# A change to a kernel

A Trainium2 kernel in raw Bass. Each change is traced through the code before it is run; then its result is given, and at the end why.

## The inputs

From the reference program:

~~~python
D_MODEL = 1024
BATCH = 1
SEQ = 512
DEPTH = 2
CTX_LEN = 256
GRID_W = 64
HEAD_DIM = 64
N_HEADS_A = 8
N_KV_A = 2
N_HEADS_B = 8
N_KV_B = 2
WINDOW = 128
BLOCK = 128
D_FF = -(-8 * D_MODEL // (3 * 256)) * 256
ROPE_THETA = 10000.0
NORM_EPS = 1e-6
NEG_INF = -1e30
Q_A = N_HEADS_A * HEAD_DIM
KV_A = N_KV_A * HEAD_DIM
Q_B = N_HEADS_B * HEAD_DIM
KV_B = N_KV_B * HEAD_DIM
IN_SIZES = (Q_A, KV_A, KV_A, Q_B, KV_B, KV_B, D_MODEL, D_MODEL)
IN_COLS = Q_A + 2 * KV_A + Q_B + 2 * KV_B + 2 * D_MODEL
ROPE_BASE = 10000.0
RW_HEADS = 4
RW_HEAD_DIM = 64
RW_DIM = RW_HEADS * RW_HEAD_DIM
RW_DECAY_RANK = 32
RW_A_RANK = 32
RW_V_RANK = 32
RW_GATE_RANK = 64
RW_GN_EPS = 64e-5
RW_IN = 3 * RW_DIM + RW_DECAY_RANK + RW_A_RANK + RW_GATE_RANK
RET_HEADS = 4
RET_HEAD_DIM = 64
RET_DIM = RET_HEADS * RET_HEAD_DIM
RET_CHUNK = 128
RET_IN = 4 * RET_DIM
MLA_HEADS = 8
MLA_NOPE = 64
MLA_ROPE = 32
MLA_V = 64
MLA_Q_RANK = 384
MLA_KV_RANK = 256
MLA_DIM = MLA_HEADS * MLA_V
ATTN_BLOCK = 128
def setup_inputs(seed=0):
    out = dict(first_inputs(seed))
    for name, value in second_inputs(seed + 1).items():
        if name != "x":
            out[name + "_2"] = value
    return out
def setup_inputs(seed=0):
    import zlib
    import numpy as np
    out = dict(_drawn_inputs(seed))
    spreads = {}
    factors = {'b_ada': 2.802,
     'norm1_g': 8.0,
     'norm2_g': 4.044,
     'q_norm_g': 8.0,
     'k_norm_g': 8.0,
     'sink_a': 8.0,
     'rw_w2_2': 3.706,
     'rw_a0_2': 3.879,
     'rw_k_k_2': 3.875,
     'rw_gn_w_2': 2.873,
     'rw_gn_b_2': 8.0,
     'rw_v0_2': 200.0,
     'mla_q_norm_2': 7.486,
     'mla_kv_norm_2': 4.463,
     'rw_v1_2': 8.0,
     'rw_v2_2': 8.0}
    for name, (base, spread) in spreads.items():
        noise = np.random.default_rng([zlib.crc32(name.encode()), seed]).standard_normal(out[name].shape)
        drawn = base * np.exp(spread * noise) if base else spread * noise
        out[name] = jnp.asarray(drawn.astype(out[name].dtype))
    for name, factor in factors.items():
        out[name] = (out[name] * factor).astype(out[name].dtype)
    return out
~~~

## The kernel

This version passes the check below. Parts that the changes do not touch are left out, as marked.

~~~python
from contextlib import ExitStack
import numpy as np
# ... lines 3 to 8 stand in the diff
AX_X = mybir.AxisListType.X
P = 128
D = 1024
KD = D // P
S = 512
C = 256
T = S + C
DEPTH = 2
HD = 64
HEADS = 8
GRID_W = 64
BLOCK = 128
DFF = 2816
KF = DFF // P
EPS = 1e-6
# ... lines 24 to 30 stand in the diff
RET_DIM, RET_HEADS = 256, 4
RW_HEADS = 4
RET_SCALE = HD ** -0.5
CHUNK = 64
Q_RANK, KV_RANK, NOPE, ROPE = 384, 256, 64, 32
Z2_R, Z2_K, Z2_V, Z2_L, Z2_RQ, Z2_RK, Z2_RV, Z2_RG, Z2_QL, Z2_KVL, Z2_KR = 0, 2, 4, 6, 7, 9, 11, 13, 15, 18, 20
Z2_TILES = 21
THETA = 10000.0
def col_units(w):
    k, n = w.shape
    kt = k // P
# ... lines 42 to 48 left out
    at = 0
# ... lines 50 to 55 left out
def weight_stream(a):
    out = []
    order = head_order()
    for l in range(DEPTH):
# ... lines 60 to 64 left out
        gate, up = col_units(a["w_ffn_gate"][l]), col_units(a["w_ffn_up"][l])
        out.append(np.stack([gate, up], axis=1).reshape(-1, P, UNIT))
        out.append(col_units(a["w_ffn_down"][l]))
    for l in range(DEPTH):
# ... lines 69 to 81 left out
        for part in range(2):
# ... lines 83 to 85 left out
        gate, up = col_units(a["w_gate_up_2"][l][:, :DFF]), col_units(a["w_gate_up_2"][l][:, DFF:])
        out.append(np.stack([gate, up], axis=1).reshape(-1, P, UNIT))
# ... lines 88 to 91 left out
def small_params(a):
    twice = lambda v: np.concatenate([v, v])[:, None]
    rows = lambda v: np.broadcast_to(v[None, :], (P, v.shape[0]))
    parts = {"final1": columns(a["final_norm_g"]), "final2": columns(a["final_norm_2"])}
# ... lines 96 to 121 left out
    before = i[:, None] < i[None, :]
# ... lines 123 to 138 left out
    before = i[:, None] < i[None, :]
# ... lines 140 to 160 left out
def pack(parts):
    at, where, rows = 0, {}, []
    for name, m in parts.items():
        where[name] = (at, m.shape[1])
        at += m.shape[1]
        rows.append(np.asarray(m, np.float32))
    return np.ascontiguousarray(np.concatenate(rows, axis=1)), where
class Count:
    def __init__(self, sem):
        self.sem, self.base = sem, 0
    def at(self, n):
        return self.base + n
class Chain:
    def __init__(self, sem):
        self.sem, self.base, self.step, self.loop = sem, 0, 0, None
    def link(self, engine, ins):
# ... lines 177 to 179 left out
        engine.wait_ge(self.sem, value if self.loop is None else self.loop + value)
    def enter(self, i, per):
        self.base, self.step = self.base + self.step, 0
        self.loop, self.per = i * per, per
    def leave(self, times):
        assert self.step == self.per, (self.step, self.per)
        self.base, self.step, self.loop = self.base + times * self.per, 0, None
# ... lines 187 to 193 stand in the diff
            if chain:
                chain.enter(i, g.body * links)
            for c in range(g.body):
                emit(i * g.body + c, c, i)
        if chain:
            chain.leave(g.turns)
    for t in range(g.turns * g.body, g.tiles):
# ... lines 201 to 230 stand in the diff
        values_in = count("values_in")
        left_v = count("left_psum_v")
        left_s = count("left_psum_s")
        act_ready = count("act_ready")
# ... lines 235 to 240 left out
        chain_v, chain_s, chain_g = chain("chain_v"), chain("chain_s"), chain("chain_g")
        z = arena[:, :].rearrange("p (n t) -> p n t", t=T)
        hidL = arena[:, 0:KF * S].rearrange("p (n t) -> p n t", t=S)
        hidC = arena[:, KF * S:KF * T].rearrange("p (n t) -> p n t", t=C)
        def col(name, n=0, w=1):
            at, _ = where[name]
            return small[:, at + n:at + n + w]
        def con(name):
            at, n = where1[name]
# ... lines 250 to 256 stand in the diff
            def load(u, c, i):
# ... lines 258 to 264 stand in the diff
            if turns:
                with sync.Fori(0, turns) as i:
                    for c in range(RING):
                        load(sync.snap(i * RING + (first + c)), c, i)
            for c in range(turns * RING, n):
                load(first + c, c, None)
            stream["sent"] = max(first, upto)
# ... lines 272 to 281 stand in the diff
                if i is not None or left_s.base:
                    pe.wait_ge(left_s.sem, t + (left_s.base - 1) if g.on_scalar else left_s.base)
# ... lines 284 to 311 stand in the diff
                sync.dma_start(small[:, :], dram["small"]).then_inc(params_in.sem, 16)
                sync.dma_start(const[:, :], dram["const1"]).then_inc(params_in.sem, 16)
                sync.dma_start(csil[:, :, :], dram["cond"]).then_inc(params_in.sem, 16)
                sync.dma_start(xL[:, :, :], dram["x"]).then_inc(params_in.sem, 16)
                sync.dma_start(xC[:, :, :], dram["ctx"]).then_inc(params_in.sem, 16)
# ... lines 317 to 319 left out
            def _(dve):
                dve.memset(eps[:, 0:1], EPS).then_inc(left_v.sem, 1)
                dve.memset(eps[:, 1:2], 64e-5).then_inc(left_v.sem, 1)
            @block.scalar
            def _(act):
                act.wait_ge(params_in.sem, 80)
                act.activation(csil[:, :, :], csil[:, :, :], ACT.Silu).then_inc(left_s.sem, 1)
# ... lines 327 to 333 stand in the diff
                    load_units(sync, stream["used"] + g.tiles + RING)
                @block.tensor
                def _(pe):
                    u0 = stream["used"]
                    def emit(t, c, i):
                        wait_unit(pe, u0 + c, 1, i)
# ... lines 340 to 350 stand in the diff
                    chain_v.link(dve, ins)
                    for n, name in enumerate(("g1", "g2")):
                        for s in range(2):
                            at = 24 * n + KD
# ... lines 355 to 357 left out
            stream["used"] += g.tiles
# ... lines 359 to 363 left out
        def norm(segs, gain_of, shift_of=None):
            n_seg, total = len(segs), sum(s[1] for s in segs)
            with nc.Block() as block:
                @block.scalar
                def _(act):
# ... lines 369 to 374 left out
                    act.wait_ge(pe_ready.sem, pe_ready.at(KD))
# ... lines 376 to 392 left out
                def _(dve):
                    dve.wait_ge(act_ready.sem, act_ready.at(KD + 1))
# ... lines 395 to 400 left out
            act_ready.base += KD + 1
            pe_ready.base += KD
            vec_ready.base += KD
# ... lines 404 to 413 stand in the diff
                    for g in gemms:
                        gemm_tensor(pe, g)
                        finish_gemm(g)
# ... lines 417 to 432 stand in the diff
                wait_tile(dve, g, t)
                dve.tensor_copy(g.zL[:, bass.ds(t + g.z0, 1), 0:S].rearrange("p a t -> p (a t)"),
                                bank(4 * (c % 2))).then_inc(left_v.sem, 1)
            def scalar(self, act, g, t, c):
                if g.on_scalar:
                    wait_tile(act, g, t)
                    act.activation(z[:, bass.ds(t + g.z0, 1), S:T].rearrange("p a t -> p (a t)"),
                                   bank(4 * (c % 2) + 1, C), ACT.Copy).then_inc(left_s.sem, 1)
# ... lines 441 to 447 stand in the diff
        def heads_norm_rope(l):
            both = l == 0
            copies = [(v, n) for v in range(2) for n in range(T // P)]
            normed = [(Z_KB, "kg", 0, T)] + [(Z_QB + j, "qg", 0, T if both else S) for j in range(4)]
            turned = [Z_KA] + [Z_QA + j for j in range(4)] + [Z_KB] + [Z_QB + j for j in range(4)]
            with nc.Block() as block:
# ... lines 454 to 479 left out
                def _(act):
                    def square(m):
# ... lines 482 to 484 left out
                        act.activation(work[:, m % 2, a:b], z[:, tile, a:b], ACT.Square).then_inc(act_ready.sem, 1)
                    for m, (v, n) in enumerate(copies):
                        act.wait_ge(values_in.sem, values_in.at(m + 1))
                        act.activation(vtok[:, n, v * P:v * P + P], bank(4 + m % 2, P),
                                       ACT.Copy).then_inc(left_s.sem, 1)
                    square(0)
                    square(1)
                    for m, (tile, g, a, b) in enumerate(normed):
# ... lines 493 to 496 left out
                        act.activation(rstd[:, m % 2, a:b], ps[:, at:at + b - a], ACT.Sqrt,
                                       bias=eps[:, 0:1]).then_inc(act_second.sem, 1)
# ... lines 499 to 501 left out
                def _(dve):
# ... lines 503 to 508 left out
                    for m, tile in enumerate(turned):
# ... lines 510 to 512 left out
                        dve.tensor_tensor(tmp[:, m % 2, 0:S], bank(4 + m % 2), con("sin1"), ALU.mult).then_inc(left_v.sem, 1)
                @block.gpsimd
                def _(pool):
                    for m, tile in enumerate(turned):
# ... lines 517 to 519 left out
                        pool.tensor_tensor(z[:, tile, 0:S], z[:, tile, 0:S], tmp[:, m % 2, 0:S],
                                           ALU.add).then_inc(pool_ready.sem, 1)
# ... lines 522 to 532 left out
        def attention(tasks, scale):
            n = len(tasks)
            T_AT, O_AT = 2048, 2048 + 896
            with nc.Block() as block:
# ... lines 537 to 567 left out
                def _(dve):
                    for i in range(n + 3):
# ... lines 570 to 574 left out
                        if i < n:
                            t, b, st = tasks[i], (i % 2) * 1024, stat[:, i % 4, :]
                            dve.wait_ge(scores_in.sem, scores_in.at(i + 1))
                            for at, mask in t["masks"]:
                                part = ps[:, b + at:b + at + P]
# ... lines 580 to 598 left out
                def _(act):
                    for i in range(n + 1):
# ... lines 601 to 610 left out
                        if 0 <= i - 1 < n:
# ... lines 612 to 616 left out
                            act.activation(tmp[:, j % 2, 0:t["keys"]], ps[:, b:b + t["keys"]], ACT.Copy).then_inc(turned_out.sem, 1)
# ... lines 618 to 642 left out
                                      "values": [v_of(0, m) for m in ctx_tiles + near], "base": base,
# ... lines 644 to 653 left out
                                          "values": [v_of(branch, m) for m in ctx_tiles],
                                          "y": hC[row, 4 * branch + pair, n * P:n * P + P]})
            return tasks
        class Merge:
            links, beside = 1, True
            def scalar(self, act, g, t, c):
                width = S + C * (len(g.segs) - 1)
                for z0 in (Z_GA, Z_GB):
                    gate = z[:, bass.ds(t + z0, 1), 0:width].rearrange("p a t -> p (a t)")
                    ins = act.activation(gate, gate, ACT.Sigmoid)
                ins.then_inc(act_ready.sem, 1)
            def vector(self, dve, g, t, c):
                wait_tile(dve, g, t)
# ... lines 667 to 673 stand in the diff
                chain_v.link(dve, ins)
                width = S + C * (len(g.segs) - 1)
                gate = z[:, bass.ds(t + Z_GA, 1), 0:width].rearrange("p a t -> p (a t)")
                dve.tensor_tensor(gate, gate, tmp[:, 0, 0:width], ALU.add).then_inc(left_v.sem, 1)
        class Residual:
            links, scalar = 0, None
            def __init__(self, gate):
# ... lines 681 to 687 stand in the diff
                ins.then_inc(left_v.sem, 1)
        class Swiglu:
            links, beside = 0, False
# ... lines 691 to 713 stand in the diff
            norm(segs1(True), lambda k, s: gain[:, 0, k, s:s + 1], lambda k, s: mod[:, k, s:s + 1])
# ... lines 715 to 730 stand in the diff
        v_first = hC[:, 0:4, :].rearrange("p (a b) t -> p a (b t)", a=2)
        def con2(name):
            at, n = where2[name]
            return arena[:, CONST2 + at:CONST2 + at + n]
# ... lines 735 to 739 left out
        def trig_tables():
# ... lines 741 to 747 left out
            turns, red = tmp[:, 1, 0:S], rstd[:, 1, 0:S]
            with nc.Block() as block:
                @block.sync
                def _(sync):
                    sync.dma_start(arena[:, CONST2:], dram["const2"]).then_inc(params_in.sem, 16)
# ... lines 753 to 783 left out
        def rwkv_prepare(l):
# ... lines 785 to 788 left out
            u0 = stream["used"]
            slot = u0 % RING
            slot2 = (u0 + 1) % RING
            with nc.Block() as block:
# ... lines 793 to 796 left out
                def _(pe):
                    wait_unit(pe, u0)
                    pe.wait_ge(low_in.sem, low_in.at(1))
                    for n in range(6):
                        mm = pe.matmul(bank(n), ring[:, slot, n * P:n * P + P], z2[:, Z2_L, :], start=True, stop=True)
                    if l > 0:
                        pe.wait_ge(shifted.sem, shifted.at(3))
# ... lines 804 to 810 stand in the diff
                        pe.wait_ge(low_out.sem, low_out.at(1))
# ... lines 812 to 818 stand in the diff
                        mm = pe.matmul(bank(2 + n), con("sum_head"), t0[:, n, :], start=True, stop=True)
                    mm.then_inc(kk_sum.sem, 1)
# ... lines 821 to 825 left out
                def _(act):
                    act.wait_ge(shifted.sem, shifted.at(1))
# ... lines 828 to 834 stand in the diff
                    if l > 0:
                        act.activation(rstd[0:RW_V, 0, 0:S], ps[0:RW_V, 6 * BANK:7 * BANK], ACT.Copy).then_inc(v_in.sem, 1)
                    for n in range(2):
                        ins = act.activation(W_A[:, n, :], bank(2 + n), ACT.Sigmoid, bias=col(f"a0{l}", n))
                    ins.then_inc(low_out.sem, 1)
                    for n in range(2):
# ... lines 841 to 847 stand in the diff
                        ins.then_inc(v_out.sem, 1)
                    act.wait_ge(kk_root.sem, kk_root.at(1))
                    act.activation(t0, W_KK, ACT.Square).then_inc(kk_sq.sem, 1)
                    act.wait_ge(kk_root.sem, kk_root.at(2))
                    act.activation(rstd[:, :, 0:S], rstd[:, :, 0:S], ACT.Sqrt).then_inc(kk_sq.sem, 1)
# ... lines 853 to 856 left out
                def _(dve):
                    link = lambda ins: chain_v.link(dve, ins)
                    for m, tile in enumerate(order):
# ... lines 860 to 862 left out
                        dve.scalar_tensor_tensor(x, d, col(f"mu{l}", tile), x, ALU.mult,
                                                 ALU.add).then_inc(shifted.sem, 1)
# ... lines 865 to 894 left out
                    dve.tensor_tensor(t0, W_L, W_LW, ALU.subtract).then_inc(expo_in.sem, 2)
# ... lines 896 to 904 left out
                    for n in range(2):
                        by_chunk = W_L[:, n, :].rearrange("p (c t) -> p c t", t=CHUNK)
                        end = by_chunk[:, :, CHUNK - 1:CHUNK].to_broadcast([P, S // CHUNK, CHUNK])
# ... lines 908 to 914 left out
                    link(dve.tensor_tensor(K, K, t1, ALU.mult))
            stream["used"] += n_units_here
# ... lines 917 to 924 stand in the diff
            "rhs_in", "rhs_out", "sa_in", "sa_out", "state_in", "state_out"))
        def rwkv_scan(l):
            tiles = S // P
# ... lines 928 to 934 left out
            part = square(tmp[:, 0, 0:512])
# ... lines 936 to 950 left out
            with nc.Block() as block:
                @block.tensor
                def _(pe):
                    def products(n, a, half, left, right):
# ... lines 955 to 960 left out
                    def matrices(n, step):
                        if step == 0:
# ... lines 963 to 966 left out
                            products(n, 0, 1, alpha, beta).then_inc(prod_in.sem, 1)
                            products(n, 2, 0, kappa, alpha)
                            products(n, 2, 1, beta, rho).then_inc(prod_in.sem, 1)
                            pe.wait_ge(prod_out.sem, prod_out.at(3 * n + 1))
                            products(n, 0, 0, kappa, rho).then_inc(prod_in.sem, 1)
# ... lines 972 to 1061 left out
                def _(pool):
                    for n in range(tiles):
                        pool.wait_ge(prod_out.sem, prod_out.at(3 * n + 1))
                        for step in range(1, 6):
                            done = 5 * n + step
                            last = 5 * n if step < 3 else done - 2
# ... lines 1068 to 1214 left out
        def rotate(tiles, rows, rot, cos, sin, block_after=None):
# ... lines 1216 to 1241 left out
        def retention(l):
# ... lines 1243 to 1246 left out
            squares, root, gate = work[:, :, 0:S], rstd[:, :, 0:S], z2[:, Z2_RG:Z2_RG + 2, :]
            y = tmp[:, :, 0:S]
            with nc.Block() as block:
# ... lines 1250 to 1282 left out
                def _(act):
                    act.activation(gate, gate, ACT.Silu)
                    for m in range(S // P):
                        act.wait_ge(ret_v.sem, ret_v.at(m + 1))
                        act.activation(v_t[:, m, :], bank(6 + m % 2, 2 * P), ACT.Copy).then_inc(ret_vout.sem, 1)
# ... lines 1288 to 1291 left out
                    act.activation(root, ps[:, 0:2 * BANK].rearrange("p (a t) -> p a t", a=2), ACT.Sqrt,
                                   bias=eps[:, 0:1]).then_inc(ret_end.sem, 1)
# ... lines 1294 to 1313 left out
        def latents(l):
            groups = [(Z2_QL, Q_RANK, "qn"), (Z2_KVL, KV_RANK, "kvn")]
            with nc.Block() as block:
                @block.scalar
                def _(act):
# ... lines 1319 to 1322 left out
                    for m, (tile, rank, g) in enumerate(groups):
                        act.wait_ge(lat_sum.sem, lat_sum.at(m + 1))
                        act.activation(rstd[:, m, 0:S], bank(m), ACT.Sqrt, bias=eps[:, 0:1], scale=D / rank).then_inc(lat_root.sem, 1)
# ... lines 1326 to 1350 left out
        def up_projections(l):
            u0 = stream["used"]
            QK = NOPE + ROPE
            last = {HEADS - 1: 3, 2 * HEADS - 1: 4, 2 * HEADS + S // P - 1: 5}
            n_tiles = 2 * HEADS + S // P
            def tile_bank(n, rows=P):
# ... lines 1357 to 1363 stand in the diff
                if n < HEADS:
                    return engine_copy(q_m[0:QK, n, :], tile_bank(n, QK))
# ... lines 1366 to 1368 left out
            with nc.Block() as block:
# ... lines 1370 to 1373 left out
                def _(pe):
                    for n in range(n_tiles):
                        if n >= 8:
                            pe.wait_ge((up_out_v, up_out_s)[n % 2].sem, (up_out_v, up_out_s)[n % 2].at((n - 8) // 2 + 1))
                        if n == 0:
                            for k in range(3):
                                wait_unit(pe, u0 + k)
                        if n == HEADS:
                            wait_unit(pe, u0 + 3)
                        if n == 2 * HEADS:
                            wait_unit(pe, u0 + 4)
                        for k in range(3 if n < HEADS else 2):
# ... lines 1386 to 1388 left out
                            elif n < 2 * HEADS:
                                at = 512 * k + NOPE * (n - HEADS)
                                mm = pe.matmul(tile_bank(n, NOPE), ring[:, (u0 + 3) % RING, at:at + NOPE],
                                               z2[:, Z2_KVL + k, :], start=(k == 0), stop=(k == 1))
                            else:
                                m = n - 2 * HEADS
# ... lines 1395 to 1403 stand in the diff
                def _(dve):
                    for n in range(0, n_tiles, 2):
# ... lines 1406 to 1408 left out
                def _(act):
                    for n in range(1, n_tiles, 2):
                        wait_up(act, n)
                        take(n, lambda out, src: act.activation(out, src, ACT.Copy)).then_inc(up_out_s.sem, 1)
# ... lines 1413 to 1416 left out
        def mla(l):
# ... lines 1418 to 1421 left out
            with nc.Block() as block:
# ... lines 1423 to 1427 left out
                def _(act):
                    act.activation(k_m[NOPE:QK, HEADS // 2:HEADS, :], shared, ACT.Copy).then_inc(spread.sem, 1)
# ... lines 1430 to 1440 left out
        L = [(0, S, xL, hL, 0)]
        trig_tables()
        params_in.base += 32
        trig_in.base += 4
# ... lines 1445 to 1451 stand in the diff
            rwkv_scan(l)
# ... lines 1453 to 1459 stand in the diff
        with nc.Block() as block:
            @block.sync
            def _(sync):
                sync.dma_start(dram["out"], xL[:, :, :]).then_inc(out_sent.sem, 16)
# ... lines 1464 to 1482 left out
def kernel(**inputs):
    import concourse.bacc as bacc
    from concourse.bass_utils import run_bass_kernel_spmd
    arrays, where, where1, where2 = laid_out(inputs)
# ... lines 1487 to 1490 left out
~~~

## The check

Each version is built for the chip and then run in the instruction-level simulator with its race detector on. The run must end, and the outputs must be finite and agree with the reference within bounds. A version can fail by a data race, a semaphore race, a deadlock, NaN or inf, wrong values, a read of memory that it has not written, or a refusal by the build. The simulator fills memory that was never written with NaN and refuses most reads of bytes that still belong to an earlier tile.

## Change 1, to the kernel above

~~~diff
--- before.py
+++ after.py
@@ -3,6 +3,7 @@
 import concourse.bass as bass
 from concourse import mybir
 F32 = mybir.dt.float32
+F32R = mybir.dt.float32r
 I32 = mybir.dt.int32
 ALU = mybir.AluOpType
 ACT = mybir.ActivationFunctionType
@@ -24,7 +25,8 @@
 NEG = -1e30
 BANK = 512
 UNIT = 1024
-RING = 6
+RING = 4
+SPLIT = 2
 Z_KA, Z_VA, Z_KB, Z_VB, Z_QA, Z_QB, Z_GA, Z_GB = 0, 1, 2, 3, 4, 8, 12, 20
 Z_TILES = 28
 RW_DIM, RW_DECAY, RW_A, RW_V, RW_GATE = 256, 32, 32, 32, 64
@@ -187,7 +189,7 @@
 class Gemm:
     def __init__(self, tiles, body, units, parts, segs):
         self.tiles, self.body, self.units, self.parts, self.segs = tiles, body, units, parts, segs
-        self.turns = tiles // body if tiles // body >= 2 else 0
+        self.turns = (tiles - 2) // body if (tiles - 2) // body >= 2 else 0
 def for_tiles(engine, g, emit, chain=None, links=0):
     if g.turns:
         with engine.Fori(0, g.turns) as i:
@@ -201,30 +203,48 @@
         emit(t, t, None)
 def build(nc, dram, where, where1, where2, n_units):
     with ExitStack() as ctx:
-        def sb(name, shape, dt=F32):
-            return ctx.enter_context(nc.sbuf_tensor(name, shape, dt))
         def count(name):
             return Count(ctx.enter_context(nc.semaphore(name)))
         def chain(name):
             return Chain(ctx.enter_context(nc.semaphore(name)))
-        ring = sb("ring", [P, RING, UNIT])
-        xL, xC = sb("xL", [P, KD, S]), sb("xC", [P, KD, C])
-        hL, hC = sb("hL", [P, KD, S]), sb("hC", [P, KD, C])
-        arena = sb("arena", [P, Z_TILES * T])
-        small = sb("small", [P, sum(n for _, n in where.values())])
-        const = sb("const", [P, sum(n for _, n in where1.values())])
-        mod = sb("mod", [P, 48, 2])
-        gain = sb("gain", [P, 2, KD, 2])
-        csil = sb("csil", [P, KD, 2])
-        eps = sb("eps", [P, 2])
-        work = sb("work", [P, 2, T])
-        rstd = sb("rstd", [P, 2, T])
-        tmp = sb("tmp", [P, 2, T])
-        vtok = sb("vtok", [P, T // P, 2 * P])
-        stat = sb("stat", [P, 4, 8])
+        place = {"end": (nc.sbuf_base + 31) // 32 * 32}
+        def at(name, shape, offset=None, dt=F32):
+            if offset is None:
+                offset = place["end"]
+                place["end"] += -(-4 * int(np.prod(shape[1:])) // 32) * 32
+            return nc.alloc_sbuf_tensor_at(name, shape, dt, offset=offset, align_bytes=32), offset
+        ring, _ = at("ring", [P, RING, UNIT])
+        xL, _ = at("xL", [P, KD, S])
+        xC, _ = at("xC", [P, KD, C])
+        hL, h_at = at("hL", [P, KD, S])
+        hC, _ = at("hC", [P, KD, C])
+        low, _ = at("low", [P, KD * T], h_at, F32R)
+        high, high_at = at("high", [P, KD * T], None, F32R)
+        arena, arena_at = at("arena", [P, Z_TILES * T])
+        arena_r, _ = at("arena_r", [P, Z_TILES * T], arena_at, F32R)
+        small, _ = at("small", [P, sum(n for _, n in where.values())])
+        const, _ = at("const", [P, sum(n for _, n in where1.values())])
+        mod, _ = at("mod", [P, 48, 2])
+        gain, _ = at("gain", [P, 2, KD, 2])
+        csil, _ = at("csil", [P, KD, 2])
+        eps, _ = at("eps", [P, 2])
+        stat, _ = at("stat", [P, 4, 8])
+        decay_end, _ = at("decay_end", [P, 2, S // CHUNK])
+        tmp, _ = at("tmp", [P, 2, T])
+        work, work_at = at("work", [P, 2, T])
+        rstd, _ = at("rstd", [P, 2, T])
+        vtok, _ = at("vtok", [P, T // P, 2 * P])
+        w_high, _ = at("w_high", [P, SPLIT, UNIT], work_at, F32R)
+        w_low, w_low_at = at("w_low", [P, SPLIT, UNIT], work_at + 4 * SPLIT * UNIT, F32R)
+        assert w_low_at + 4 * SPLIT * UNIT <= place["end"] <= nc.sbuf_usable_end
+        state, _ = at("state", [P, 2, P], high_at)
         ps = ctx.enter_context(nc.psum_tensor("ps", [P, 8 * BANK], F32))
         landed = [count(f"unit_landed{n}") for n in range(RING)]
-        unit_used = count("unit_used")
+        unit_free = count("unit_free")
+        unit_high = count("unit_high")
+        split_used = count("split_used")
+        high_ready = count("high_ready")
+        low_ready = count("low_ready")
         params_in = count("params_in")
         out_sent = count("out_sent")
         consts_set = count("consts_set")
@@ -250,7 +270,7 @@
             return const[:, at:at + n]
         def bank(n, w=BANK):
             return ps[:, n * BANK:n * BANK + w]
-        stream = {"used": 0, "sent": 0}
+        stream = {"used": 0, "sent": 0, "split": 0}
         def load_units(sync, upto):
             first, upto = stream["sent"], min(upto, n_units)
             weights = dram["weights"]
@@ -258,7 +278,7 @@
                 slot = (first + c) % RING
                 src = weights[bass.ds(u, 1)].rearrange("a p c -> (a p) c") if i is not None else weights[u]
                 if i is not None or u >= RING:
-                    sync.wait_ge(unit_used.sem, u - RING + 1)
+                    sync.wait_ge(unit_free.sem, u - RING + 1)
                 sync.dma_start(ring[:, slot, :], src).then_inc(landed[slot].sem, 16)
             n = upto - first
             turns = n // RING if first >= RING and n // RING >= 2 else 0
@@ -272,10 +292,39 @@
         def wait_unit(pe, u, turns=0, i=None):
             value = 16 * (u // RING + 1)
             pe.wait_ge(landed[u % RING].sem, value if i is None else i * (16 * turns) + value)
+        def split_unit(act, dve, v, u, c, i, turns):
+            slot, place = (stream["split"] + c) % SPLIT, (stream["used"] + c) % RING
+            if act:
+                wait_unit(act, stream["used"] + c, turns, i)
+                if i is not None or stream["split"] + c >= SPLIT:
+                    act.wait_ge(split_used.sem, v + (stream["split"] + 1 - SPLIT))
+                act.activation(w_high[:, slot, :], ring[:, place, :], ACT.Copy).then_inc(unit_high.sem, 1)
+            if dve:
+                dve.wait_ge(unit_high.sem, v + (stream["split"] + 1))
+                dve.tensor_tensor(w_low[:, slot, :], ring[:, place, :], w_high[:, slot, :].bitcast(F32),
+                                  ALU.subtract).then_inc(unit_free.sem, 1)
+        def split_first(act, dve, gemms):
+            tiles = gemms[0].split
+            for k, parts in enumerate(tiles):
+                if k in (0, 4):
+                    split_unit(act, dve, k // 4, k // 4, k // 4, None, 0)
+                for src, hi, lo in parts:
+                    if act:
+                        ins = act.activation(hi, src, ACT.Copy)
+                if act:
+                    ins.then_inc(high_ready.sem, 1)
+                if dve:
+                    dve.wait_ge(high_ready.sem, high_ready.at(k + 1))
+                    for src, hi, lo in parts:
+                        ins = dve.tensor_tensor(lo, src, hi.bitcast(F32), ALU.subtract)
+                    ins.then_inc(low_ready.sem, 1)
+        def split_ahead(act, dve, g, t, c, i):
+            for j in range(2, 2 + g.units):
+                if i is not None or g.first + c * g.units + j < g.total:
+                    split_unit(act, dve, t * g.units + (g.first + j), None, g.first + c * g.units + j, i,
+                               g.body * g.units // RING)
         def gemm_tensor(pe, g):
-            u0, per_turn = stream["used"], g.body * g.units // RING
             assert not g.turns or (g.body * g.units) % RING == 0
-            g.u0 = u0
             def emit(t, c, i):
                 if i is not None or left_v.at(t) >= 2:
                     pe.wait_ge(left_v.sem, t + (left_v.base - 1))
@@ -284,28 +333,55 @@
                 seen = set()
                 for p, part in enumerate(g.parts):
                     for n, (unit, kt, k) in enumerate(part):
-                        u = u0 + c * g.units + unit
-                        if u not in seen:
-                            seen.add(u)
-                            wait_unit(pe, u, per_turn, i)
-                        for s, x, width in g.segs:
-                            mm = pe.matmul(bank(4 * (c % 2) + 2 * p + s, width), ring[:, u % RING, kt * P:kt * P + P],
-                                           x[:, k, :], start=(n == 0), stop=(n == len(part) - 1))
+                        v = g.first + c * g.units + unit
+                        if v not in seen:
+                            seen.add(v)
+                            pe.wait_ge(unit_free.sem, t * g.units + (stream["used"] + g.first + unit + 1))
+                        if i is None and t == 0 and g.first == 0:
+                            pe.wait_ge(low_ready.sem, low_ready.at(k + 1))
+                        slot = (stream["split"] + v) % SPLIT
+                        hi_w, lo_w = (w[:, slot, kt * P:kt * P + P] for w in (w_high, w_low))
+                        products = [(w, x) for w, x in ((hi_w, 1), (hi_w, 2), (lo_w, 1))]
+                        for m, (w, x) in enumerate(products):
+                            for s, width in g.segs:
+                                mm = pe.matmul(bank(4 * (c % 2) + 2 * p + s, width), w, g.split[k][s][x],
+                                               start=(n == 0 and m == 0), stop=(n == len(part) - 1 and m == 2))
                         last_of_unit = not any(q[0] == unit for q in part[n + 1:]) and not any(
                             q[0] == unit for later in g.parts[p + 1:] for q in later)
                         if last_of_unit:
-                            mm.then_inc(unit_used.sem, 1)
+                            mm.then_inc(split_used.sem, 1)
             for_tiles(pe, g, emit)
-            stream["used"] += g.tiles * g.units
         def wait_tile(engine, g, t):
-            engine.wait_ge(unit_used.sem, t * g.units + (g.u0 + g.units))
+            engine.wait_ge(split_used.sem, t * g.units + (stream["split"] + g.first + g.units))
         def finish_gemm(g):
             left_v.base += g.tiles
             if g.on_scalar:
                 left_s.base += g.tiles
         K8 = [[(0, k, k) for k in range(KD)]]
-        def segments(both, L, Cc):
-            return [(0, L, S), (1, Cc, C)] if both else [(0, L, S)]
+        def segments(both):
+            return [(0, S), (1, C)] if both else [(0, S)]
+        CONST2 = Z_TILES * T - sum(n for _, n in where2.values())
+        hiL = high[:, 0:KD * S].rearrange("p (k t) -> p k t", t=S)
+        hiC = high[:, KD * S:].rearrange("p (k t) -> p k t", t=C)
+        loL = low[:, 0:KD * S].rearrange("p (k t) -> p k t", t=S)
+        loC = low[:, KD * S:].rearrange("p (k t) -> p k t", t=C)
+        def split_h(both, L, Cc):
+            return [[(L[:, k, :], hiL[:, k, :], loL[:, k, :])] +
+                    ([(Cc[:, k, :], hiC[:, k, :], loC[:, k, :])] if both else []) for k in range(KD)]
+        def split_hidden(both):
+            spans = [arena_r[:, n:n + S] for n in range(KF * T if both else KF * S, (Z_TILES * T if both else CONST2) - S + 1, S)]
+            spans += [high[:, n:n + S] for n in range(0, KD * T, S)]
+            after = max(0, KF - len(spans))
+            spans += [low[:, n * S:n * S + S] for n in range(after)]
+            at_c = after * S
+            out = []
+            for k in range(KF):
+                out.append([(hidL[:, k, :], spans[k], arena_r[:, k * S:k * S + S])])
+                if both:
+                    lo_at = KF * S + k * C
+                    out[k].append((hidC[:, k, :], low[:, at_c + k * C:at_c + k * C + C], arena_r[:, lo_at:lo_at + C]))
+            assert not both or at_c + KF * C <= KD * T
+            return out
         with nc.Block() as block:
             @block.sync
             def _(sync):
@@ -327,7 +403,7 @@
                 act.wait_ge(left_s.sem, 1)
         left_v.base, left_s.base, params_in.base = 2, 1, 80
         def adaln(l):
-            g = Gemm(48, 6, 1, K8, None)
+            g = Gemm(48, 4, 1, K8, None)
             with nc.Block() as block:
                 @block.sync
                 def _(sync):
@@ -340,11 +416,11 @@
                         for k in range(KD):
                             mm = pe.matmul(ps[:, bass.ds(t * 2, 2)], ring[:, (u0 + c) % RING, k * P:k * P + P],
                                            csil[:, k, :], start=(k == 0), stop=(k == KD - 1))
-                        mm.then_inc(unit_used.sem, 1)
+                        mm.then_inc(unit_free.sem, 1)
                     for_tiles(pe, g, emit)
                 @block.vector
                 def _(dve):
-                    dve.wait_ge(unit_used.sem, stream["used"] + g.tiles)
+                    dve.wait_ge(unit_free.sem, stream["used"] + g.tiles)
                     by_seg = bank(0, 96).rearrange("p (n s) -> p n s", s=2)
                     for s in range(2):
                         ins = dve.tensor_tensor(mod[:, :, s], by_seg[:, :, s], col(f"b_ada{l}", 0, 48), ALU.add)
@@ -404,10 +480,15 @@
         def segs1(both):
             return [(0, S, xL, hL, 0)] + ([(S, C, xC, hC, 1)] if both else [])
         def project(gemms, evict, end=None):
+            total = sum(g.tiles * g.units for g in gemms)
+            first = 0
+            for g in gemms:
+                g.first, g.total = first, total
+                first += g.tiles * g.units
             with nc.Block() as block:
                 @block.sync
                 def _(sync):
-                    load_units(sync, stream["used"] + sum(g.tiles * g.units for g in gemms) + RING)
+                    load_units(sync, stream["used"] + total + RING)
                 saved = left_v.base, left_s.base
                 @block.tensor
                 def _(pe):
@@ -417,16 +498,28 @@
                 left_v.base, left_s.base = saved
                 @block.vector
                 def _(dve):
+                    split_first(None, dve, gemms)
                     for g in gemms:
-                        for_tiles(dve, g, lambda t, c, i: evict.vector(dve, g, t, c), chain_v, evict.links)
+                        def emit(t, c, i):
+                            split_ahead(None, dve, g, t, c, i)
+                            evict.vector(dve, g, t, c)
+                        for_tiles(dve, g, emit, chain_v, evict.links)
                         finish_gemm(g)
                 left_v.base, left_s.base = saved
                 @block.scalar
                 def _(act):
+                    split_first(act, None, gemms)
                     for g in gemms:
-                        if evict.scalar and (g.on_scalar or evict.beside):
-                            for_tiles(act, g, lambda t, c, i: evict.scalar(act, g, t, c))
+                        def emit(t, c, i):
+                            split_ahead(act, None, g, t, c, i)
+                            if evict.scalar:
+                                evict.scalar(act, g, t, c)
+                        for_tiles(act, g, emit)
                         finish_gemm(g)
+            stream["used"] += total
+            stream["split"] += total
+            high_ready.base += len(gemms[0].split)
+            low_ready.base += len(gemms[0].split)
         class ToZ:
             links, beside = 0, False
             def vector(self, dve, g, t, c):
@@ -441,7 +534,8 @@
         def input_projection(l):
             gemms = []
             for z0, tiles, both in ((Z_KA, 4, True), (Z_QA, 24, l == 0)):
-                g = Gemm(tiles, 6, 1, K8, segments(both, hL, hC))
+                g = Gemm(tiles, 4, 1, K8, segments(both))
+                g.split = split_h(True, hL, hC)
                 g.z0, g.on_scalar, g.zL = z0, both, z
                 gemms.append(g)
             project(gemms, ToZ())
@@ -667,7 +761,7 @@
                 dve.wait_ge(act_ready.sem, t + act_ready.at(1))
                 dve.wait_ge(left_v.sem, t + left_v.base)
                 for part, z0, dst in ((0, Z_GA, None), (1, Z_GB, tmp)):
-                    for s, _, w in g.segs:
+                    for s, w in g.segs:
                         gate = z[:, bass.ds(t + z0, 1), s * S:s * S + w].rearrange("p a t -> p (a t)")
                         out = gate if dst is None else tmp[:, 0, s * S:s * S + w]
                         ins = dve.tensor_tensor(out, gate, bank(4 * (c % 2) + 2 * part + s, w), ALU.mult)
@@ -681,7 +775,7 @@
                 self.gate = gate
             def vector(self, dve, g, t, c):
                 wait_tile(dve, g, t)
-                for s, _, w in g.segs:
+                for s, w in g.segs:
                     x = (xL, xC)[s][:, bass.ds(t, 1), :].rearrange("p a t -> p (a t)")
                     gate = 1.0 if self.gate is None else mod[:, bass.ds(t + self.gate, 1), s]
                     ins = dve.scalar_tensor_tensor(x, bank(4 * (c % 2) + s, w), gate, x, ALU.mult, ALU.add)
@@ -691,23 +785,23 @@
             def scalar(self, act, g, t, c):
                 wait_tile(act, g, t)
                 act.wait_ge(left_v.sem, t + (left_v.base - 1))
-                for s, _, w in g.segs:
+                for s, w in g.segs:
                     ins = act.activation(tmp[:, c % 2, s * S:s * S + w], bank(4 * (c % 2) + s, w), ACT.Silu)
                 ins.then_inc(left_s.sem, 1)
             def vector(self, dve, g, t, c):
                 dve.wait_ge(left_s.sem, t + left_s.at(1))
-                for s, _, w in g.segs:
+                for s, w in g.segs:
                     out = (hidL, hidC)[s][:, bass.ds(t, 1), :].rearrange("p a t -> p (a t)")
                     ins = dve.tensor_tensor(out, tmp[:, c % 2, s * S:s * S + w], bank(4 * (c % 2) + 2 + s, w), ALU.mult)
                 ins.then_inc(left_v.sem, 1)
-        def gemm(tiles, body, units, parts, segs, on_scalar=False):
+        def gemm(tiles, body, units, parts, segs, split, on_scalar=False):
             g = Gemm(tiles, body, units, parts, segs)
-            g.on_scalar = on_scalar
+            g.split, g.on_scalar = split, on_scalar
             return g
         def mlp(both, gate):
-            project([gemm(KF, 6, 2, [[(0, k, k) for k in range(KD)], [(1, k, k) for k in range(KD)]],
-                          segments(both, hL, hC), True)], Swiglu())
-            project([gemm(KD, 2, 3, [[(k // 8, k % 8, k) for k in range(KF)]], segments(both, hidL, hidC))], Residual(gate))
+            project([gemm(KF, 2, 2, [[(0, k, k) for k in range(KD)], [(1, k, k) for k in range(KD)]],
+                          segments(both), split_h(both, hL, hC), True)], Swiglu())
+            project([gemm(KD, 4, 3, [[(k // 8, k % 8, k) for k in range(KF)]], segments(both), split_hidden(both))], Residual(gate))
         for l in range(DEPTH):
             both = l == 0
             adaln(l)
@@ -715,16 +809,14 @@
             input_projection(l)
             heads_norm_rope(l)
             attention(tasks1(l), HD ** -0.5)
-            project([gemm(KD, 6, 1, [[(0, k, k) for k in range(4)], [(0, 4 + k, 4 + k) for k in range(4)]],
-                          segments(both, hL, hC))], Merge())
+            project([gemm(KD, 4, 1, [[(0, k, k) for k in range(4)], [(0, 4 + k, 4 + k) for k in range(4)]],
+                          segments(both), split_h(both, hL, hC))], Merge())
             act_ready.base += KD
-            project([gemm(KD, 6, 1, K8, segments(both, z[:, Z_GA:Z_GB, 0:S], z[:, Z_GA:Z_GB, S:T]))], Residual(16))
+            project([gemm(KD, 4, 1, K8, segments(both), split_h(both, z[:, Z_GA:Z_GB, 0:S], z[:, Z_GA:Z_GB, S:T]))], Residual(16))
             norm(segs1(both), lambda k, s: gain[:, 1, k, s:s + 1], lambda k, s: mod[:, 24 + k, s:s + 1])
             mlp(both, 40)
         norm([(0, S, xL, xL, 0)], lambda k, s: col("final1", k))
         Z2 = Z2_TILES * S
-        n_const2 = sum(n for _, n in where2.values())
-        CONST2 = Z_TILES * T - n_const2
         assert KF * S <= CONST2 and Z2 + 6 * 2 * S <= CONST2
         z2 = arena[:, 0:Z2].rearrange("p (n t) -> p n t", t=S)
         cos_ret, sin_ret, cos_mla, sin_mla = (xC[:, 2 * n:2 * n + 2, :].rearrange("p a t -> p (a t)") for n in range(4))
@@ -804,7 +896,7 @@
                         for n in range(2):
                             mm = pe.matmul(ps[0:RW_V, 6 * BANK:7 * BANK], ring[:, slot, 768 + RW_V * n:768 + RW_V * n + RW_V],
                                            V[:, n, :], start=(n == 0), stop=(n == 1))
-                    mm.then_inc(unit_used.sem, 1)
+                    mm.then_inc(unit_free.sem, 1)
                     if l > 0:
                         wait_unit(pe, u0 + 1)
                         pe.wait_ge(v_in.sem, v_in.at(1))
@@ -812,7 +904,7 @@
                         for n in range(2):
                             mm = pe.matmul(bank(n), ring[0:RW_V, slot2, n * P:n * P + P], rstd[0:RW_V, 0, 0:S],
                                            start=True, stop=True)
-                        mm.then_inc(unit_used.sem, 1)
+                        mm.then_inc(unit_free.sem, 1)
                     pe.wait_ge(kk_sq.sem, kk_sq.at(1))
                     pe.wait_ge(low_out.sem, low_out.at(3))
                     for n in range(2):
@@ -828,7 +920,7 @@
                     low = z2[:, Z2_L, :]
                     act.activation(low[0:RW_DECAY, :], low[0:RW_DECAY, :], ACT.Tanh)
                     act.activation(low[64:128, :], low[64:128, :], ACT.Sigmoid).then_inc(low_in.sem, 1)
-                    act.wait_ge(unit_used.sem, u0 + 1)
+                    act.wait_ge(unit_free.sem, u0 + 1)
                     for n in range(2):
                         ins = act.activation(W_LW[:, n, :], bank(n), ACT.Sigmoid, bias=col(f"w0{l}", n))
                     ins.then_inc(low_out.sem, 1)
@@ -841,7 +933,7 @@
                         ins = act.activation(W_G[:, n, :], bank(4 + n), ACT.Copy)
                     ins.then_inc(low_out.sem, 1)
                     if l > 0:
-                        act.wait_ge(unit_used.sem, u0 + 2)
+                        act.wait_ge(unit_free.sem, u0 + 2)
                         act.wait_ge(shifted.sem, shifted.at(7))
                         for n in range(2):
                             ins = act.activation(t1[:, n, :], bank(n), ACT.Sigmoid, bias=col(f"v0{l}", n))
@@ -917,8 +1009,6 @@
             for c, n in ((low_in, 1), (low_out, 3), (v_in, int(l > 0)), (v_out, int(l > 0)), (kk_sq, 2), (kk_sum, 1), (kk_root, 2),
                          (bonus_in, 1), (bonus_sum, 1), (expo_in, 4), (expo_out, 4), (shifted, 7)):
                 c.base += n
-        decay_end = sb("decay_end", [P, 2, S // CHUNK])
-        state = sb("state", [P, 2, P])
         prod_in, prod_out, tok_in, tok_out, part_in, part_out, level_in, level_out, mask_out = (count(n) for n in (
             "prod_in", "prod_out", "tok_in", "tok_out", "part_in", "part_out", "level_in", "level_out", "mask_out"))
         rhs_in, rhs_out, sa_in, sa_out, state_in, state_out = (count(n) for n in (
@@ -1357,7 +1447,7 @@
                 return ps[0:rows, (n % 8) * BANK:(n % 8 + 1) * BANK]
             def wait_up(engine, n):
                 if n in last:
-                    engine.wait_ge(unit_used.sem, u0 + last[n])
+                    engine.wait_ge(unit_free.sem, u0 + last[n])
                 else:
                     engine.wait_ge(up_in.sem, up_in.at(n + 1 - sum(m < n for m in last)))
             def take(n, engine_copy):
@@ -1395,9 +1485,9 @@
                                 mm = pe.matmul(tile_bank(n), z2[:, Z2_KVL + k, m * P:m * P + P],
                                                ring[:, (u0 + 4) % RING, 512 * k:512 * k + 512], start=(k == 0), stop=(k == 1))
                             if n == HEADS - 1:
-                                mm.then_inc(unit_used.sem, 1)
+                                mm.then_inc(unit_free.sem, 1)
                         if n in last and n != HEADS - 1:
-                            mm.then_inc(unit_used.sem, 1)
+                            mm.then_inc(unit_free.sem, 1)
                         elif n not in last:
                             mm.then_inc(up_in.sem, 1)
                 @block.vector
@@ -1445,7 +1535,7 @@
         trig_out.base += 4
         for l in range(DEPTH):
             norm(L, lambda k, s: col(f"attn{l}", k))
-            g = gemm(Z2_TILES, 6, 1, K8, segments(False, hL, hC))
+            g = gemm(Z2_TILES, 4, 1, K8, segments(False), split_h(False, hL, hC))
             g.z0, g.zL = 0, z2
             project([g], ToZ())
             rwkv_prepare(l)
@@ -1453,7 +1543,7 @@
             rwkv_finish(l)
             retention(l)
             mla(l)
-            project([gemm(KD, 6, 1, K8, segments(False, hL, hC))], Residual(None))
+            project([gemm(KD, 4, 1, K8, segments(False), split_h(False, hL, hC))], Residual(None))
             norm(L, lambda k, s: col(f"ffn{l}", k))
             mlp(False, None)
         norm([(0, S, xL, xL, 0)], lambda k, s: col("final2", k))
~~~

### Trace

1. The diff in order.
- `F32R` is added. `RING` goes 6→4 and `SPLIT = 2` is new.
- `Gemm.turns` becomes `(tiles - 2) // body`.
- SBUF is placed by hand. `low` lies over hL/hC, `high` is new, `arena_r` lies over arena, `w_high`/`w_low` lie over work/rstd/vtok, and `state` lies over high.
- `unit_used` splits into `unit_free`, `unit_high` and `split_used`. `high_ready` and `low_ready` are added.
- `split_unit`, `split_first` and `split_ahead` are new.
- `gemm_tensor` issues three products per k and moves the `used` advance out. `wait_tile` uses `split_used`.
- `split_h` and `split_hidden` supply operand views; `segments` now gives only segment numbers and widths.
- adaln and rwkv/up projections count on `unit_free`. `project` adds splitting on scalar and vector. Bodies become 4, 2, 4.

2. Space. ring 16384, xL+xC 24576, h 24576, high 24576, arena 86016, tmp/work/rstd 18432, vtok 6144, and small items 800 come to 201504 bytes, leaving about 11.4 KB of roughly 208 KiB for `small` and `const`. Their widths are in lines left out, so the total cannot be formed.

3. Overlays of the weight halves. w_high takes bytes 0–8191 from work_at and w_low takes 8192–16383. work is 0–6143, rstd 6144–12287, vtok 12288–18431. tmp lies before work_at, so Merge and Swiglu keep their tmp. vtok is last needed by attention, an earlier block than the Merge projection.

4. Hidden split, both segments. The hi spans in arena_r run from 16896 to 20992 by 512: 9. `high` gives 12, making 21 for KF = 22, so `after` = 1. Context highs start at low[512] and end at 512+5632 = 6144 = KD*T, which fits. The lo halves lie on their own source. `high_ready` orders scalar's read of the source before vector's overwrite. With one segment, `KF * S` = 11264 and CONST2 ≥ 16896 give at least 11+12 = 23 spans. So `after` = 0, and v_first in hC is untouched by low.

5. Unit counting. split_first makes units 0 and 1; tile t makes t·units+2 to t·units+units+1. For Swiglu, 22 tiles of 2 units: turns = 20//2 = 10, looped t 0..19. The last looped tile makes units 40 and 41. The tail tile 20 makes 42 and 43, and tile 21 makes none by the `< g.total` test. Total 44, matching `stream["split"] += total`. For the 21-tile gemm, turns = 19//4 = 4; looped t ends at 15, making unit 17, and the tail makes 18, 19, 20. Body·units is 4 or 12, a multiple of both RING and SPLIT, so static slots hold.

6. Can the split ring deadlock? Unit v waits `split_used >= split + v - 1`, that is, unit v-2 consumed. For units = 3, tile 0 creates unit 2 after unit 0's matmuls, unit 3 after unit 1's, unit 4 after unit 2's. PE needs only units 0 and 1 beforehand, and its bank waits concern tile t-2, evicted earlier in both engines' program order. The chain progresses.

7. Ring release. Sync reloads a slot when `unit_free >= u-3`. Vector increments it on the subtract, which follows `unit_high` and hence scalar's read. In up_projections five units pass through four slots: unit u0+4 needs u0+1, given by `if n == HEADS - 1: mm.then_inc(unit_free.sem, 1)` at k = 0 of n = 7, the last reader of unit u0. PE asks for u0+4 only at n = 16. The sync lines there are left out.

8. adaln: turns = 46//4 = 11, looped tiles 0..43, tail 4; landed rises 16 per slot each turn, matching `wait_unit(pe, u0 + c, 1, i)`.

9. split_first on scalar writes hi for each k (k = 0..7 with `split_h`) and increments `high_ready`; vector writes lo and increments `low_ready`. PE's only wait on them is `if i is None and t == 0 and g.first == 0: pe.wait_ge(low_ready.sem, low_ready.at(k + 1))`. Does tile 0 always come with i None? In `for_tiles`, when `g.turns` is nonzero, tile 0 is emitted inside the Fori with i a register, so the condition is false.

10. By project. Input projection: the first gemm has 4 tiles, turns = 2//4 = 0, so tile 0 is unrolled and waits for all eight; the second follows on the same in-order PE queue. Merge and Residual: 8 tiles, 6//4 = 1, set to 0, so they wait. Swiglu: turns 10, tile 0 in the loop, no `low_ready` wait at all. The tail tiles have t = 20 and 21, so none waits there either. The 21-tile model-two projection has turns 4 and the same gap.

11. Does another wait cover Swiglu's tile 0? `left_v` needs base-1 and `left_s` base-1, both already met on entry. `unit_free >= used + 1` means vector finished w_low of unit 0, which in `split_first` precedes every lo at k = 0..7 and follows nothing but unit 0's high copy. Part 0 of tile 0 uses only unit 0 yet reads k = 0..7. Even unit 1's release comes before lo of k = 4..7. `gemm_tensor` and `project` show no wait before `for_tiles` on PE.

12. Consequence in layer 0's Swiglu: after `unit_free` reaches used+1, PE reads hiL[:, 0, :] while scalar may be writing it, and loL[:, 0, :] over hL while vector's `dve.tensor_tensor(lo, src, ...)` writes it. Nothing orders these accesses. The engines run independently and synchronise only through semaphores, as the Trainium skill's architecture overview says. The bytes of `high` were written earlier (old high), so there stale finite data is read, not unwritten memory.

13. Remaining places. `state` over `high` is used in rwkv_scan, between projections; its initialisation is left out, so nothing is claimed. PSUM parity stays 4*(c%2) since bodies are even. The F32R copies and subtracts write F32R outputs, and the matmul pairs are both F32R. The Trainium skill does not say more about that dtype's producers.

14. Weighing: the missing wait lies on every schedule, since no chain connects the hi/lo writes to PE's first reads in looped first gemms. Wrong sums could follow, but the unordered access comes first. A build refusal from space or dtype is possible but unsupported. The forecast is a data race in the first Swiglu projection.

Verdict before the run: it fails with a data race (chance of passing: 4 in 100).

### Result

The version failed with a data race.

~~~text
RaceCondition: Single-core race (core 0)
READ(high_55) without proper synchronization with prior op WRITE(high_55) which is Activation instruction #469, but this READ is only synchronized with Activation instructions through #468.
Prior Instruction I-6930 : ACT Activation out=[dt.float32r@high_55_set:[[6144, 128], [1, 512]]] in=[dt.float32@hL_52_set:[[4096, 128], [1, 512]], 0, 1, 0] func=ActivationFunctionType.Copy 
Current Instruction I-6403 :  PE Matmult wait:S[unit_free]>=R[PE_tmp_6400] out=[dt.float32@ps_set:[[4096, 128], [1, 512]]] in=[dt.float32r@high_55_set:[[6144, 128], [1, 512]], dt.float32r@w_high_70_set:[[2048, 128], [1, 128]]] start_tensor_calc=True stop_tensor_calc=False tile_size=(128, 128) tile_position=(0, 0) 
~~~

## Trying a fix

Steps 9 to 11 found this. The wait `S[unit_free]` covers Activation through #468, unit 0's high copy. #469 is the next scalar instruction, the copy from hL into high that PE reads. A looped first gemm never waits on `low_ready`.

~~~diff
--- before.py
+++ after.py
@@ -326,4 +326,6 @@
         def gemm_tensor(pe, g):
             assert not g.turns or (g.body * g.units) % RING == 0
+            if g.turns and g.first == 0:
+                pe.wait_ge(low_ready.sem, low_ready.at(len(g.split)))
             def emit(t, c, i):
                 if i is not None or left_v.at(t) >= 2:
~~~

The wait stands before the loop and asks for every `low_ready` increment of `split_first`. Each of those follows its `high_ready`, so both halves are covered in Swiglu and in the 21-tile projection. No deadlock follows, because `split_first` makes only units 0 and 1 and needs nothing from the waiting matmuls. Unrolled gemms keep their waits. The main risk is a fault hidden behind this one, in the overlays, in left-out lines or in accuracy. Chance of passing: 82 in 100.

The patched version passed the check.

The run confirms that one wait on `low_ready` before the loop of a looped first gemm is enough for this check; the patched version was not run on a chip. The patch cures the fault at both printed looped first gemms, Swiglu and the 21-tile projection. It orders more than is needed: PE waits for all eight tiles before its first matmul, so the first tile's matmuls can no longer run beside the later splits of the activations.

## Why change 1 failed

The rule is that a read of bytes another engine writes needs a wait, or a chain of waits, that is met only after that write has completed; a wait on an earlier instruction of the writing engine covers nothing after it. Here `low_ready` serves for the high halves as well, because vector waits on `high_ready` before each low half. It comes from the message, and from the Trainium skill's overview: engines synchronise only through semaphores. A chip could therefore read old or half-written halves too (not run).

Before the change, PE read `hL` itself, and no write to it ran beside the matmuls of `project`.

The trace in hindsight. The forecast was right, and by the true cause. Steps 9 to 11 decided it: tile 0 lies in the loop, the wait needs `i is None`, and unit 0's release precedes every low half.

One figure is off: step 2's "about 11.4 KB". About 212,800 − 201504 is about 11,300 bytes, about 11.3 KB; the verdict does not rest on it.

Step 3 (last use of `vtok`), step 7 (last reader of unit `u0`) and step 13 (`state`) lean partly on left-out lines. The failing run was built and reached the simulator, which settles the space and dtype doubts for the build.

To carry over. When a wait is emitted under `i is None and t == 0`, check for each caller whether tile 0 is unrolled or falls inside the loop, and if it is in the loop, what the remaining waits on the reading engine actually cover.
